# A change to a kernel

A Trainium2 kernel in raw Bass. Each change is traced through the code before it is run; then its result is given, and at the end why.

## The inputs

From the reference program:

~~~python
D_MODEL = 1024
BATCH = 1
SEQ = 512
DEPTH = 2
DEC_BATCH = 8
DEC_SEQ = 1
PAST_LEN = 512
PAGE_SIZE = 128
M_HEADS = 4
M_HEAD_DIM = 128
G_HEADS = 4
G_KEY_DIM = 64
G_VAL_DIM = 128
G_GATE_RANK = 16
G_GATE_TAU = 16.0
A_HEADS = 8
A_QK_DIM = 64
A_V_DIM = 128
CHUNK = 64
Q_BLOCK = 128
FFN_HIDDEN = 2816
CONV_WIDTH = 3
NORM_EPS = 1e-6
N_REC_LAYERS = (DEPTH + 1) // 2
N_ATT_LAYERS = DEPTH // 2
M_W = M_HEADS * M_HEAD_DIM
GK_W = G_HEADS * G_KEY_DIM
GV_W = G_HEADS * G_VAL_DIM
REC_IN_SIZES = (M_W, M_W, M_W, M_W, M_HEADS, M_HEADS, GK_W, GK_W, GV_W, GV_W, G_GATE_RANK)
REC_IN_W = sum(REC_IN_SIZES)
REC_OUT_W = M_W + GV_W
A_QK_W = A_HEADS * 2 * A_QK_DIM
A_V_W = A_HEADS * A_V_DIM
ATT_IN_W = 2 * A_QK_W + A_V_W
kernel_name = 'hybrid_mlstm_gla_diffattn_convffn_step'
~~~

The reference program's inputs, by name, type and shape:

~~~text
x_prompt: float32 [1, 512, 1024]
x_sample: float32 [8, 1, 1024]
state_mlstm_C: float32 [1, 8, 4, 128, 128]
state_mlstm_n: float32 [1, 8, 4, 128]
state_mlstm_m: float32 [1, 8, 4]
state_gla_S: float32 [1, 8, 4, 64, 128]
state_ffn_conv: float32 [2, 8, 2, 2816]
cache_k: float32 [1, 40, 128, 8, 128]
cache_v: float32 [1, 40, 128, 8, 128]
page_table: int32 [8, 4]
norm_mix_g: float32 [2, 1024]
norm_ffn_g: float32 [2, 1024]
rec_w_in: float32 [1, 1024, 3608]
rec_b_mgate: float32 [1, 8]
rec_w_gate_up: float32 [1, 16, 256]
rec_b_gate: float32 [1, 256]
rec_m_norm_g: float32 [1, 128]
rec_g_norm_g: float32 [1, 128]
rec_w_out: float32 [1, 1024, 1024]
att_w_in: float32 [1, 1024, 3072]
att_q_norm_g: float32 [1, 64]
att_k_norm_g: float32 [1, 64]
att_lambda_q1: float32 [1, 64]
att_lambda_k1: float32 [1, 64]
att_lambda_q2: float32 [1, 64]
att_lambda_k2: float32 [1, 64]
att_out_norm_g: float32 [1, 128]
att_w_out: float32 [1, 1024, 1024]
ffn_w_up: float32 [2, 1024, 2816]
ffn_w_gate: float32 [2, 1024, 2816]
ffn_conv_w: float32 [2, 3, 2816]
ffn_conv_b: float32 [2, 2816]
ffn_w_down: float32 [2, 2816, 1024]
~~~

## The kernel

This version passes the check below. Parts that the changes do not touch are left out, as marked.

~~~python
import math
from contextlib import ExitStack
import concourse.bass as bass
import numpy as np
from concourse import mybir
P = 128
D_MODEL, T, B = 1024, 512, 8
NT = T + B
HALF = NT // 2
KT = D_MODEL // P
M_HEADS, G_PAIRS, A_HEADS, A_QK = 4, 2, 8, 64
G_KEY = 64
FFN = 2816
FT = FFN // P
KD = FT // 2
PAGE, PAGES, POOL = 128, 4, 40
# ... lines 17 to 19 left out
LC_G = 128
NC_G = T // LC_G
BLK = 32
# ... lines 23 to 25 left out
NEG = -1e30
# ... lines 27 to 30 left out
RAW = 4
PHASES = [("rec_in", S_REC_IN, KT), ("rec_out", S_OUT, KT), ("ffn0", S_FFN, KT), ("down0", S_DOWN, KD),
          ("att_q", A_HEADS, KT), ("att_kv", 2 * A_HEADS, KT), ("att_out", S_OUT, KT), ("ffn1", S_FFN, KT), ("down1", S_DOWN, KD)]
FIRST_SLABS = [28, 0, 4, 8, 12]
HEAD_SLABS = [[13, 1, 5, 9, 24, 25], [14, 2, 6, 10, 26, 27], [15, 3, 7, 11, 16, 17], [18, 19, 20, 21, 22, 23]]
REC_TILES = FIRST_SLABS + sum(HEAD_SLABS, [])
PER_HEAD = len(HEAD_SLABS[0])
FIRST = {}
# ... lines 39 to 43 left out
PARAMS = [("g_mix0", KT), ("g_ffn0", KT), ("g_mix1", KT), ("g_ffn1", KT),
# ... lines 45 to 53 left out
    at, out = 0, {}
# ... lines 55 to 58 left out
class Steps:
    def __init__(self, sem, names):
        self.sem, self.names = sem, names.split()
        self.n = len(self.names)
    def at(self, name, r=0):
        return r * self.n + self.names.index(name) + 1
    def all(self, r):
        return r * self.n
def build(nc, a):
    F32, F32R, I32 = mybir.dt.float32, mybir.dt.float32r, mybir.dt.int32
    ALU, ACT, AX = mybir.AluOpType, mybir.ActivationFunctionType, mybir.AxisListType
    V, S, G, TE = nc.vector, nc.scalar, nc.gpsimd, nc.tensor
    ds = bass.ds
    ctx = ExitStack()
    with ctx:
        END = 229344
        def place(name, shape, dt=F32, at=None):
            size = 4 * int(np.prod(shape[1:]))
            size += -size % 32
            assert at[0] + size <= END, (name, at[0] + size)
            t = nc.alloc_sbuf_tensor_at(name, shape, dt, offset=at[0])
            at[0] += size
            return t
        def sem(name):
            return ctx.enter_context(nc.semaphore(name))
# ... lines 84 to 88 left out
        one = place("one", [P, 1], at=hold)
        conv_end = place("conv_end", [P, FT, 2 + B], at=hold)
        raw = place("raw", [P, RAW, KD * P], at=hold)
        w_hi = place("w_hi", [P, 2, KD * P], F32R, at=hold)
        w_lo = place("w_lo", [P, 2, KD * P], F32R, at=hold)
        pages_at = hold[0]
        k_pages = place("k_pages", [P, PAGES, D_MODEL], at=[pages_at])
# ... lines 96 to 100 left out
        at = [norm_at]
# ... lines 102 to 104 left out
        at = [region]
# ... lines 106 to 118 left out
        at = [work]
# ... lines 120 to 126 left out
        at = [work]
# ... lines 128 to 146 left out
        at = [region]
# ... lines 148 to 152 left out
        at = [region + 12 * NT * 4]
# ... lines 154 to 157 left out
        at = [rows_at]
# ... lines 159 to 161 left out
        at = [work]
# ... lines 163 to 171 left out
        at = [region]
# ... lines 173 to 180 left out
        at = [region]
        n_hi = place("n_hi", [P, KT, NT], F32R, at=at)
        n_lo = place("n_lo", [P, KT, NT], F32R, at=at)
        zq = place("zq", [P, A_HEADS, NT], at=at)
        catt = place("catt", [P, columns(CONSTS_ATT)[1]], at=at)
        ptab = place("ptab", [1, B * PAGES], I32, at=at)
        lam = place("lam", [P, 4], at=at)
        coef = place("coef", [P, 2], at=at)
        g_o2 = place("g_o2", [P, 1], at=at)
        qs = place("qs", [P, A_HEADS, B], at=at)
        ks = place("ks", [P, A_HEADS, B], at=at)
        vs = place("vs", [P, A_HEADS, B], at=at)
        qn = place("qn", [P, 2, NT], at=at)
        kn = place("kn", [P, 2, NT], at=at)
# ... lines 195 to 198 left out
        mx = place("mx", [P, 2, 2], at=at)
        sm = place("sm", [P, 2, 2], at=at)
        rs = place("rs", [P, 2, 2], at=at)
        s_sc = place("s_sc", [P, PAGES, 16], at=at)
        s_m = place("s_m", [P, 1], at=at)
        s_dm = place("s_dm", [P, 16], at=at)
        m_all = place("m_all", [P, B, 16], at=at)
        l_all = place("l_all", [P, B, 16], at=at)
        s_sum = place("s_sum", [P, 16], at=at)
        vn = place("vn", [P, NT], at=at)
        at_t = place("at_t", [P, 2, T], at=at)
        sq3 = place("sq3", [P, 3, NT], at=at)
# ... lines 211 to 219 stand in the diff
        o_rows = place("o_rows", [P, P], at=at)
        s_o = place("s_o", [P, 64], at=at)
        s_o2 = place("s_o2", [P, 64], at=at)
        s_r2 = place("s_r2", [P, 2, 64], at=at)
        ps = ctx.enter_context(nc.psum_tensor("ps", [P, 8, 512], F32))
        def p_(name, k=0, n=None):
            lo, hi = columns(PARAMS)[0][name]
            return par[:, lo + k:(hi if n is None else lo + k + n)]
        def c_(name):
            for table, t in ((CONSTS, cst), (CONSTS_REC, crec), (CONSTS_ATT, catt)):
                cols = columns(table)[0]
                if name in cols:
                    return t[:, cols[name][0]:cols[name][1]]
# ... lines 233 to 238 left out
        IDENT, ONES = c_("ident"), c_("ones")
# ... lines 240 to 244 left out
        crec_in, catt_in, ptab_in = sem("crec_in"), sem("catt_in"), sem("ptab_in")
# ... lines 246 to 259 left out
        nP = Steps(sem("norm_pe"), "sum")
        gtD = Steps(sem("gate_dve"), "f i neg lf b m lfm ms ri a nm r20 r21 r22 r23 s0 s1 s2 mo0")
        gtA = Steps(sem("gate_act"), "exp ln acol")
        gtP = Steps(sem("gate_pe"), "acol")
        mP = Steps(sem("mlstm_pe"), "bc0 bc1 bc2 bcs scores vtr ktr num0 st0 num1 st1 num2 st2 num3 st3 dens ssq")
        mA = Steps(sem("mlstm_act"), "ws wi en e kt vt abs abs_s sq lr rms")
        mD = Steps(sem("mlstm_dve"), "em qw ve p cn0 cn1 cn2 cn3 nend den rden h vw kw nw ns nq kv cs cq hs dn rd hs2 t mix")
        hA, hD = Steps(sem("mlstm_out_act"), "hi"), Steps(sem("mlstm_out_dve"), "lo")
# ... lines 268 to 273 left out
        fD = Steps(sem("ffn_dve"), "u t0 t1 s1 t2 s0 scaled prod lo")
        dA = Steps(sem("gla_decay_act"), "one same far near kend qe aend")
        dD = Steps(sem("gla_decay_dve"), "bc far near kend one qk_far qk_near kd qd")
        gP = Steps(sem("gla_pe"), "vt kdt nearA nearB far st vb oi os")
        gA = Steps(sem("gla_act"), "vt kdt far as diag osc")
        gD = Steps(sem("gla_dve"), "n16 n8 n4 n2 n1 n0 s0 s1 s2 s3 kv ss")
        gG = Steps(sem("gla_pool"), "dv sa")
        zG = Steps(sem("gla_zero"), "att")
        oP = Steps(sem("gla_out_pe"), "ssq0 ssq1")
        oA = Steps(sem("gla_out_act"), "sq0 sq1 lr0 rms0 lr1 rms1 hi0 hi1")
        oD = Steps(sem("gla_out_dve"), "tp0 t0 mix0 tp1 t1 mix1 lo0 lo1")
        small = Steps(sem("small"), "one eps")
        pads = Steps(sem("pads"), "pad")
        NEXT = "sqq lrq rq kr sqk vr lrk rk vt ssq ssk vtr qn kn"
# ... lines 288 to 304 stand in the diff
        past_out, past_in = sem("past_out"), sem("past_in")
        eA = Steps(sem("heads_act"), "hi0 hi1 hi2")
        eD = Steps(sem("heads_dve"), "lo0 lo1 lo2")
        block = ctx.enter_context(nc.Block())
        def wait(eng, steps, name, r=0):
            eng.wait_ge(steps.sem, steps.at(name, r))
        def is_a_wait(v):
            return not isinstance(v, int) or v > 0
        @block.sync
        def _(sp):
            def load_slab(name, nk, i, s):
# ... lines 316 to 320 left out
                sp.dma_start(raw[:, slot, 0:nk * P], a["w_" + name][4 * i + s]).then_inc(landed[slot], 16)
            def load_phase(name, groups):
                nk = dict((n, k) for n, _, k in PHASES)[name]
                first, end = groups
                if end - first <= 1:
                    for i in range(first, end):
# ... lines 327 to 348 left out
            def load_page(cache, buf, landed_, b, j, free=None):
                page = sp.value_load(ptab[0:1, ds(PAGES * b + j, 1)], min_val=0, max_val=POOL - 1)
# ... lines 351 to 392 left out
        def _(pe):
# ... lines 394 to 443 left out
            def slab_part(n, buf, ks, bank, hi=h_hi, lo=h_lo):
                if ks[0] == 0:
                    pe.wait_ge(lo_split, n + 1)
                for k in ks:
                    w = slice(k * P, (k + 1) * P)
                    for g in range(2):
                        for w_part, m_part in ((w_hi, hi), (w_hi, lo), (w_lo, hi)):
                            ins = TE.matmul(half(bank, g), w_part[:, buf, w], m_part[:, k, g * HALF:(g + 1) * HALF],
                                            start=k == 0 and w_part is w_hi and m_part is hi,
                                            stop=k == KT - 1 and w_part is w_lo)
                if KT - 1 in ks:
                    ins.then_inc(slab_done, 1)
# ... lines 456 to 474 left out
            for h in range(M_HEADS):
                q, k, v = z[:, h, :], z[:, 4 + h, :], z[:, 8 + h, :]
                first = len(FIRST_SLABS) + PER_HEAD * h
                def part(j, k0=0, k1=KT):
                    n = first + j
                    if k0 == 0:
                        pe.wait_ge(drained, n)
                    slab_part(n, n % 2, range(k0, k1), 2)
# ... lines 483 to 555 left out
            for p in range(G_PAIRS):
# ... lines 557 to 584 left out
                for c in range(NC_G):
                    for hh in range(2):
                        r = slice(64 * hh, 64 * hh + 64)
                        at_ = c * LC_G
# ... lines 589 to 635 left out
            out_ready = lambda k: (hD.sem, hD.at("lo")) if k < 4 else (oD.sem, oD.at(f"lo{k % 2}", (k - 4) // 2))
# ... lines 637 to 642 left out
            wait(pe, oD, "t1", G_PAIRS - 1)
# ... lines 644 to 650 left out
            project("att_q", A_HEADS, done=1, rooted=1)
            pe.wait_ge(catt_in, 16)
            HALVES = c_("ones_half")
# ... lines 654 to 657 left out
            def v_rows(steps):
                for c in range(4):
                    ins = TE.transpose(ps[:, 0, c * P:(c + 1) * P], vn[:, c * P:(c + 1) * P], IDENT)
                ins.then_inc(steps.sem, 1)
            slab = FIRST["att_kv"]
            pe.wait_ge(drained, FIRST["att_q"] + 5)
            pe.wait_ge(n_low, KT)
            slab_part(slab, slab % 2, range(KT // 2), 0, n_hi, n_lo)
            pe.wait_ge(drained, slab)
            wait(pe, lamD, "prod")
            TE.matmul(ps[:, 5, 0:2], ONES[0:64, :], lam[0:64, 0:2], start=True, stop=True).then_inc(lamP.sem, 1)
            wait(pe, bA, "sqs")
            TE.matmul(ps[:, 6, 0:64], HALVES, qs_r[:, :, :].rearrange("p h b -> p (h b)"), start=True,
                      stop=True).then_inc(bP.sem, 1)
            slab_part(slab, slab % 2, range(KT // 2, KT), 0, n_hi, n_lo)
# ... lines 673 to 681 stand in the diff
            def head(h, u, r_=None, first=False, last=False):
                sP_, sA_, sD_, r = (zP, zA, zD, 0) if last else (aP, aA, aD, h)
                n = FIRST["att_kv"] + 2 * (h + 1)
                bufs = (FIRST["att_kv"] % 2, (FIRST["att_kv"] + 1) % 2)
                def part(s, k0, k1):
                    if not last:
                        slab_part(n + s, bufs[s], range(k0, k1), 0, n_hi, n_lo)
                def scores(i):
# ... lines 690 to 696 stand in the diff
                    for c in range(i + 1):
                        ins = TE.transpose(ps[:, 4, c * P:(c + 1) * P], a_att[:, i % 2, c * P:(c + 1) * P], IDENT)
                    ins.then_inc(sP_.sem, 1)
                def values(i):
                    wait(pe, sA_, f"att{i}", r)
# ... lines 702 to 704 left out
                    ins.then_inc(sP_.sem, 1)
                if first:
                    wait(pe, bD, "kn")
                else:
                    wait(pe, aD, "kn", h - 1)
                scores(0)
                if first:
                    wait(pe, bA, "vt")
# ... lines 713 to 734 stand in the diff
                part(0, 4, 6)
                values(0)
                wait(pe, sA_, "ex1", r)
                scores(2)
                turn(1)
                part(0, 6, 8)
                values(1)
                wait(pe, sA_, "ex2", r)
                scores(3)
                turn(2)
                if not last:
                    wait(pe, sA_, "sqk", r)
                part(1, 0, 3)
                values(2)
                turn(3)
# ... lines 750 to 758 stand in the diff
                ins.then_inc(sP_.sem, 1)
                part(1, 6, 8)
                wait(pe, sD_, "dmx", r)
                TE.matmul(ps[:, 7, 0:16], ONES[0:16, :], s_dm[0:16, :], start=True, stop=True).then_inc(sP_.sem, 1)
                if not last:
                    wait(pe, sA_, "ex3", r)
                    sums(2, 1, sP_)
                wait(pe, sA_, "sqo", r)
                TE.matmul(ps[:, 4, :], ONES, sq3[:, 2, 0:T], start=True, stop=True).then_inc(sP_.sem, 1)
                if not last:
                    wait(pe, sA_, "vr", r)
                    v_rows(sP_)
                wait(pe, sA_, "se", r)
                wait(pe, sD_, "sub", r)
# ... lines 773 to 777 left out
                ins.then_inc(sP_.sem, 1)
                wait(pe, sD_, "ls", r)
                wait(pe, sA_, "ro", r)
                TE.matmul(ps[:, 4, 0:16], ONES, s_sum[:, :], start=True, stop=True).then_inc(sP_.sem, 1)
# ... lines 782 to 786 left out
            wait(pe, tD, "new1")
            TE.matmul(ps[:, 0, 0:P], ONES, s_new[:, :], start=True, stop=True).then_inc(tP.sem, 1)
# ... lines 789 to 839 left out
        def _(act):
# ... lines 841 to 913 left out
                        act.wait_ge(fD.sem, fD.at("s0", r))
                        S.activation(ge[:, :], cc[:, :], ACT.Gelu_apprx_tanh).then_inc(fA.sem, 1)
                    else:
                        act.wait_ge(fD.sem, fD.at("prod", r))
# ... lines 918 to 941 left out
            for h in range(M_HEADS):
                first = len(FIRST_SLABS) + PER_HEAD * h
# ... lines 944 to 983 left out
            def decays(p):
# ... lines 985 to 990 left out
                flat = lev[:, :, :].rearrange("p l t -> p (l t)")
# ... lines 992 to 1007 left out
            def scores(p):
                wait(act, gP, "far", p)
                wait(act, zG, "att")
                far = ps[:, 0:2, :].rearrange("p h (c t) -> p h c t", t=LC_G)
                for r, t in ((slice(0, 64), slice(64, 128)), (slice(0, 32), slice(32, 64)), (slice(64, 96), slice(96, 128))):
                    ins = S.copy(g_att[r, :, :, t], far[r, :, :, t])
                ins.then_inc(gA.sem, 1)
                S.activation(a_s[:, :], log_a[:, p, T:NT], ACT.Exp).then_inc(gA.sem, 1)
                wait(act, gD, "n0", p)
                for blk in range(4):
                    r = slice(blk * BLK, (blk + 1) * BLK)
                    ins = S.copy(g_att[r, :, :, r].rearrange("p h c t -> p (h c) t"),
                                 g_near[r, :, :, :].rearrange("p h c t -> p (h c) t"))
                ins.then_inc(gA.sem, 1)
# ... lines 1022 to 1029 left out
            def outputs(p, banks):
# ... lines 1031 to 1033 left out
                for hh in range(2):
                    wait(act, oD, f"mix{hh}", p)
                    S.copy(h_hi[:, 4 + 2 * p + hh, :], hn[:, hh, :]).then_inc(oA.sem, 1)
# ... lines 1037 to 1040 left out
            wait(act, mD, "mix", M_HEADS - 1)
            S.copy(h_hi[:, 0:4, :], z[:, 12:16, :]).then_inc(hA.sem, 1)
            scores(0)
# ... lines 1044 to 1047 left out
            scores(1)
# ... lines 1049 to 1057 left out
            S.preload_act_table_set(LN_EXP)
            wait(act, lamP, "sum")
            S.activation(lam[:, 2:4], ps[:, 5, 0:2], ACT.Exp).then_inc(lamA.sem, 1)
            def zq_of(h):
                return zq[:, h, :] if isinstance(h, int) else zq[:, ds(h, 1), :].rearrange("p o t -> p (o t)")
# ... lines 1063 to 1068 stand in the diff
            wait(act, bP, "ssq")
            rsqrt(two(rs3[:, 0, :]), pair(2), A_QK, bA, "lrq").then_inc(bA.sem, 1)
            act.wait_ge(slab_done, F_KV + 1)
# ... lines 1072 to 1077 stand in the diff
            wait(act, bP, "ssk")
            rsqrt(two(rs3[:, 1, :]), pair(4), A_QK, bA, "lrk").then_inc(bA.sem, 1)
            wait(act, bP, "vtr")
            S.copy(v_t2[:, 0, :, :].rearrange("p c v -> p (c v)"), ps[:, 0, :]).then_inc(bA.sem, 1)
# ... lines 1082 to 1091 stand in the diff
                    S.copy(at_t[:, k % 2, 0:(k + 1) * P], ps[:, 4, 0:(k + 1) * P]).then_inc(sA_.sem, 1)
# ... lines 1093 to 1102 stand in the diff
                copy_t(1)
                exps(2)
                if not last:
                    n0 = F_KV + 2 * (h + 1)
                    act.wait_ge(slab_done, n0 + 1)
                    S.copy(two(kraw[:, :]), pair(0)).then_inc(sA_.sem, 1)
                    S.activation(two(sq3[:, 1, :]), pair(0), ACT.Square).then_inc(sA_.sem, 1)
                    split("att_kv", i, 2 * (h0 + 2), KT)
                copy_t(2)
                exps(3)
                if last:
                    S.copy(n_hi[:, 0:4, 0:T], zq[:, 0:4, 0:T]).then_inc(eA.sem, 1)
                copy_t(3)
                if last:
                    S.copy(n_hi[:, 4:7, 0:T], zq[:, 4:7, 0:T]).then_inc(eA.sem, 1)
                wait(act, sP_, "v3", r)
                S.activation(sq3[:, 2, 0:T], ps[:, 5, :], ACT.Square).then_inc(sA_.sem, 1)
                if not last:
                    act.wait_ge(slab_done, n0 + 2)
                    act.wait_ge(vn_out, 16 * (h + 1))
                    wait(act, aG, "vs", h)
                    S.copy(two(vn[:, :]), pair(0)).then_inc(sA_.sem, 1)
# ... lines 1125 to 1131 stand in the diff
                wait(act, sP_, "sso", r)
                rsqrt(rs3[:, 2, 0:T], ps[:, 4, :], P, sA_, "lro", r).then_inc(sA_.sem, 1)
                if not last:
                    wait(act, sP_, "vtr", r)
                    S.copy(v_t2[:, 1 - u, :, :].rearrange("p c v -> p (c v)"), ps[:, 0, :]).then_inc(sA_.sem, 1)
                else:
                    wait(act, zD, "mix")
                    S.copy(n_hi[:, A_HEADS - 1, 0:T], zq[:, A_HEADS - 1, 0:T]).then_inc(eA.sem, 1)
                wait(act, sP_, "pv", r)
                if not (last or isinstance(h, int)) or h:
                    act.wait_ge(past_out, 16 * h)
                S.copy(o_row, ps[:, 6, 0:2 * P]).then_inc(sA_.sem, 1)
            head(0, 0, 0, 0)
            with act.Fori(0, (A_HEADS - 2) // 2) as i:
                for w in range(2):
# ... lines 1147 to 1154 stand in the diff
            rsqrt(s_r2[:, 1, :], ps[:, 6, 0:64], P, tA, "lr").then_inc(tA.sem, 1)
            wait(act, tD, "mix")
            S.copy(n_hi[:, :, T:NT], s_o2[:, :].rearrange("p (b h) -> p h b", b=B)).then_inc(tA.sem, 1)
            act.sem_inc(drained, 2 * A_HEADS)
            act.wait_ge(vn_out, 16 * A_HEADS)
# ... lines 1160 to 1163 left out
        def add_squares(eng, ops, r, c):
# ... lines 1165 to 1167 left out
            else:
                eng.wait_ge(summed, max(KT * r - 1, 0) + c)
                ops.tensor_tensor(ssum[:, :], ssum[:, :], sq[:, c % 2, :], ALU.add).then_inc(summed, 1)
        @block.vector
        def _(dve):
            def split(name, i, s, nk):
                n = FIRST[name] + s
                dve.wait_ge(hi_split, 4 * i + (n + 1))
                V.tensor_tensor(w_lo[:, n % 2, 0:nk * P], raw[:, n % RAW, 0:nk * P],
                                w_hi[:, n % 2, 0:nk * P].bitcast(F32), ALU.subtract).then_inc(lo_split, 1)
            def norm(gain):
                wait(dve, nA, "rms")
                def lo(c):
# ... lines 1181 to 1235 left out
            def ffn(layer):
                name = f"ffn{layer}"
                cw, cb, cs = (columns(PARAMS)[0][f"{n}{layer}"][0] for n in ("conv_w", "conv_b", "conv_s"))
                def drain(i, s):
# ... lines 1240 to 1255 left out
                        dve.wait_ge(fD.sem, fD.at("t0", r))
# ... lines 1257 to 1260 left out
                        dve.wait_ge(fD.sem, fD.at("s1", r))
# ... lines 1262 to 1265 left out
                    else:
# ... lines 1267 to 1271 left out
                        dve.wait_ge(fD.sem, fD.at("prod", r))
                        dve.sem_inc(drained, 2)
                        dve.wait_ge(fA.sem, fA.at("hi", r))
                        lo = a_lo[:, ds(m, 1), :] if not isinstance(m, int) else a_lo[:, m:m + 1, :]
# ... lines 1276 to 1302 left out
            V.tensor_tensor(r_s[:, 0:B], f_neg[:, T:NT], p_("m0")[0:4, :], ALU.add).then_inc(gtD.sem, 1)
# ... lines 1304 to 1323 left out
            def cols_(ap, n):
                return ap.unsqueeze(1).to_broadcast([P, n, ap.shape[1]])
            for h in range(M_HEADS):
# ... lines 1327 to 1346 left out
                flat = e_mat[:, :, :].rearrange("p c t -> p (c t)")
# ... lines 1348 to 1455 left out
            def near(p):
# ... lines 1457 to 1460 left out
                for n in range(len(NEAR) + 2):
                    if n % 3 == 0:
                        wait(dve, gP, "nearA" if n == 0 else "nearB", p)
                    part = ps[:, 3 + n // 3 * 2:5 + n // 3 * 2, (n % 3) * LC_G:(n % 3 + 1) * LC_G]
# ... lines 1465 to 1518 left out
            sample_states(1)
            outputs(1)
            walk(dve, "rec_out", split, out_drain("rec_out", 1, "g_ffn0", True))
            ffn(0)
# ... lines 1523 to 1528 stand in the diff
            V.tensor_scalar(lam[:, 0:1], lam[:, 0:1], LAM_INIT, None, ALU.add).then_inc(lamD.sem, 1)
            V.memset(coef[:, 0:1], 1.0).then_inc(lamD.sem, 1)
            wait(dve, lamD, "lam")
            V.tensor_copy(coef[:, 1:2], lam[:, 0:1]).then_inc(lamD.sem, 1)
            V.tensor_scalar(g_o2[:, :], p_("g_out"), 1.0 - LAM_INIT, None, ALU.mult).then_inc(lamD.sem, 1)
            dve.wait_ge(catt_in, 16)
# ... lines 1535 to 1544 stand in the diff
            wait(dve, bA, "rk")
            V.scalar_tensor_tensor(out=kn[:, 0, :], in0=kraw[:, :], scalar=p_("g_k"), in1=rs3[:, 1, :], op0=ALU.mult,
                                   op1=ALU.mult).then_inc(bD.sem, 1)
            def finish():
                V.memset(s_new[:, :], 0.0).then_inc(tD.sem, 1)
                wait(dve, aG, "vs", A_HEADS - 1)
                wait(dve, tD, "zero")
                for c in range(2):
                    g = slice(64 * c, 64 * c + 64)
                    V.tensor_tensor(s_new[g, :].rearrange("p (b h c) -> p b h c", b=B, c=2)[:, :, :, c],
                                    qs[g, :, :].rearrange("p h b -> p b h"), ks[g, :, :].rearrange("p h b -> p b h"),
                                    ALU.mult).then_inc(tD.sem, 1)
                for n, (start, end) in enumerate(((0, 4), (4, 7), (7, 8))):
                    wait(dve, eA, f"hi{n}")
                    V.tensor_tensor(n_lo[:, start:end, 0:T], zq[:, start:end, 0:T], n_hi[:, start:end, 0:T].bitcast(F32),
                                    ALU.subtract).then_inc(eD.sem, 1)
            def head(h, u, i, h0, last=False):
                sP_, sA_, sD_, r = (zP, zA, zD, 0) if last else (aP, aA, aD, h)
# ... lines 1563 to 1574 stand in the diff
                    wait(dve, sA_, f"ex{k}", r)
                    V.reciprocal(rs[:, b, :], sm[:, b, :]).then_inc(sD_.sem, 1)
                    wait(dve, sD_, f"r{k}", r)
                    V.tensor_tensor(rs[:, b, :], rs[:, b, :], coef[:, :], ALU.mult).then_inc(sD_.sem, 1)
                    wait(dve, sD_, f"rc{k}", r)
                    V.tensor_scalar(e_att[:, b, 1, w], e_att[:, b, 1, w], rs[:, b, 1:2], None, ALU.mult).then_inc(sD_.sem, 1)
                    wait(dve, sD_, f"e{k}", r)
                    if k >= 2:
                        wait(dve, sP_, f"t{k - 2}", r)
                    V.scalar_tensor_tensor(out=a_att[:, b, w], in0=e_att[:, b, 0, w], scalar=rs[:, b, 0:1],
# ... lines 1585 to 1624 stand in the diff
                V.tensor_tensor(s_sc[:, :, :], s_sc[:, :, :], cols_(ps[:, 7, 0:16], PAGES), ALU.subtract).then_inc(sD_.sem, 1)
                if not last:
                    split("att_kv", i, 2 * (h0 + 2) + 1, KT)
                wait(dve, sA_, "se", r)
                V.tensor_reduce(s_sum[:, :], s_sc[:, :, :].rearrange("p j k -> p k j"), AX.X, ALU.add).then_inc(sD_.sem, 1)
                if not last:
                    wait(dve, sA_, "rk", r)
                    if h0:
                        dve.wait_ge(kn_out, 16 * h)
                    V.scalar_tensor_tensor(out=kn[:, 1 - u, :], in0=kraw[:, :], scalar=p_("g_k"), in1=rs3[:, 1, :],
                                           op0=ALU.mult, op1=ALU.mult).then_inc(sD_.sem, 1)
                wait(dve, sA_, "ro", r)
                V.scalar_tensor_tensor(out=at_(zq, h, slice(0, T)), in0=ps[:, 5, :], scalar=g_o2[:, :], in1=rs3[:, 2, 0:T],
                                       op0=ALU.mult, op1=ALU.mult).then_inc(sD_.sem, 1)
                if last:
                    finish()
                wait(dve, sP_, "sum", r)
                V.tensor_copy(at_(l_all, h, slice(0, 16)), ps[:, 4, 0:16]).then_inc(sD_.sem, 1)
            head(0, 0, 0, 0)
            with dve.Fori(0, (A_HEADS - 2) // 2) as i:
                for w in range(2):
                    head(2 * i + (1 + w), 1 - w, i, 1 + w)
            head(A_HEADS - 1, 1, 0, A_HEADS - 1, last=True)
            m_, l_ = (t[:, :, :].rearrange("p b k -> p (b k)") for t in (m_all, l_all))
            new, w_past, w_new, m_both, total, out = (t[:, :] for t in s_w)
            def halves(t, c):
                return t.rearrange("p (k c) -> p k c", c=2)[:, :, c]
# ... lines 1652 to 1658 stand in the diff
            wait(dve, tA, "ex")
            V.tensor_tensor(total, l_, w_past, ALU.mult).then_inc(tD.sem, 1)
            wait(dve, tD, "l1")
            V.tensor_tensor(total, total, w_new, ALU.add).then_inc(tD.sem, 1)
            wait(dve, tD, "l2")
            V.reciprocal(total, total).then_inc(tD.sem, 1)
            V.tensor_tensor(new.rearrange("p (b h c) -> p b h c", b=B, c=2), w_new.rearrange("p (b h c) -> p b h c", b=B, c=2),
                            vs[:, :, :].rearrange("p h b -> p b h").unsqueeze(3).to_broadcast([P, B, A_HEADS, 2]),
                            ALU.mult).then_inc(tD.sem, 1)
            wait(dve, tP, "turn")
            V.tensor_tensor(out, ps[:, 1, 0:P], w_past, ALU.mult).then_inc(tD.sem, 1)
            wait(dve, tD, "o1")
            V.tensor_tensor(out, out, new, ALU.add).then_inc(tD.sem, 1)
            wait(dve, tD, "o2")
            V.tensor_tensor(out, out, total, ALU.mult).then_inc(tD.sem, 1)
            wait(dve, tD, "o3")
            V.tensor_scalar(s_o2[:, :], halves(out, 1), lam[:, 0:1], None, ALU.mult).then_inc(tD.sem, 1)
            wait(dve, tD, "c1")
            V.tensor_tensor(s_o[:, :], halves(out, 0), s_o2[:, :], ALU.subtract).then_inc(tD.sem, 1)
            wait(dve, tA, "rms")
            V.scalar_tensor_tensor(out=s_o2[:, :], in0=s_o[:, :], scalar=g_o2[:, :], in1=s_r2[:, 1, :], op0=ALU.mult,
                                   op1=ALU.mult).then_inc(tD.sem, 1)
            wait(dve, tA, "hi")
            V.tensor_tensor(n_lo[:, :, T:NT], s_o2[:, :].rearrange("p (b h) -> p h b", b=B), n_hi[:, :, T:NT].bitcast(F32),
                            ALU.subtract).then_inc(tD.sem, 1)
# ... lines 1684 to 1687 left out
        def _(pool):
            def times_rows(out, a_, row, n):
                return G.tensor_tensor(out, a_, row.unsqueeze(2).to_broadcast([P, B, n]), ALU.mult)
            def spread(out, row, n=B):
                return G.tensor_tensor(out, IDENT.unsqueeze(1).to_broadcast([P, n, P]),
                                       row.unsqueeze(2).to_broadcast([P, n, P]), ALU.mult)
# ... lines 1694 to 1734 left out
            for p in range(G_PAIRS):
# ... lines 1736 to 1742 left out
                if p == 0:
                    wait(pool, hD, "lo")
# ... lines 1745 to 1748 left out
                wait(pool, gD, "s3", p)
# ... lines 1750 to 1758 left out
            G.memset(ub[:, :, 0:2], 0.0).then_inc(pads.sem, 1)
            pool.wait_ge(fD.sem, fD.all(FT))
            pool.dma_start(a["o_conv"][0], conv_end[:, :, :]).then_inc(conv_out, 16)
            for c in range(KT):
# ... lines 1763 to 1775 stand in the diff
                    wait(pool, aD, "kn", h - 1)
                one_head = slice(h, h + 1) if isinstance(h, int) else ds(h, 1)
                G.tensor_copy(ks[:, one_head, :], kn[:, u:u + 1, T:NT]).then_inc(aG.sem, 1)
                pool.dma_start(a["o_k"][:, one_head, :], kn[:, u:u + 1, :]).then_inc(kn_out, 16)
                if first:
                    wait(pool, bA, "vr")
                else:
                    wait(pool, aA, "vr", h - 1)
                G.tensor_copy(vs[:, one_head, :], vn[:, T:NT].rearrange("p (o b) -> p o b", o=1)).then_inc(aG.sem, 1)
                pool.dma_start(a["o_v"][:, one_head, :], vn[:, :].rearrange("p (o t) -> p o t", o=1)).then_inc(vn_out, 16)
            head(0, 0, True)
# ... lines 1787 to 1793 stand in the diff
            pool.wait_ge(slab_done, FIRST["ffn1"])
            G.memset(ub[:, :, 0:2], 0.0).then_inc(pads.sem, 1)
            pool.wait_ge(fD.sem, fD.all(2 * FT))
            pool.dma_start(a["o_conv"][1], conv_end[:, :, :]).then_inc(conv_out, 16)
# ... lines 1798 to 1806 left out
            pool.wait_ge(kn_out, 16 * A_HEADS)
            pool.wait_ge(vn_out, 16 * A_HEADS)
# ... lines 1809 to 1816 left out
def rec_columns(w):
    last = np.zeros((w.shape[0], P), w.dtype)
    last[:, 0:4], last[:, 32:36], last[:, 64:80] = w[:, 2048:2052], w[:, 2052:2056], w[:, 3592:3608]
    return np.concatenate([w[:, 0:2048], w[:, 2056:3592], last], axis=1)
def constants():
    f = np.float32
    i = np.arange(P)
    before = (i[:, None] <= i[None, :])
    lo = i < 64
    causal_t = np.where(before, 0, NEG).astype(f)
# ... lines 1827 to 1829 left out
    at_, to_ = i[:, None] % BLK, np.arange(BLK)[None, :]
    near = [(at_ // (2 * m) == to_ // (2 * m)) & (at_ % (2 * m) < m) & (to_ % (2 * m) >= m) for m in NEAR + (1,)]
    near.append(at_ == to_)
    t = np.arange(T)
    cst = {"ident": np.eye(P), "ones": np.ones((P, P))}
# ... lines 1835 to 1841 stand in the diff
def kernel(**inputs):
    import concourse.bacc as bacc
    from concourse.bass_utils import run_bass_kernel_spmd
    v = {k: np.asarray(x) for k, x in inputs.items()}
    f = np.float32
# ... lines 1847 to 1852 left out
    cst, rec, att = constants()
# ... lines 1854 to 1876 left out
    att_kv = np.stack([att_in[A_HEADS:2 * A_HEADS], att_in[2 * A_HEADS:]], 1).reshape(2 * A_HEADS, P, D_MODEL)
    arrays = {
        "x": tokens, "cst": packed(CONSTS, cst), "crec": packed(CONSTS_REC, rec), "catt": packed(CONSTS_ATT, att),
        "par": packed(PARAMS, par),
        "w_rec_in": slabs(rec_columns(v["rec_w_in"][0]))[REC_TILES], "w_rec_out": slabs(v["rec_w_out"][0]),
        "w_att_q": att_in[:A_HEADS], "w_att_kv": np.concatenate([att_kv, slabs(v["att_w_out"][0])]),
# ... lines 1883 to 1886 left out
        "cache_k": v["cache_k"][0].reshape(POOL, PAGE, D_MODEL), "cache_v": v["cache_v"][0].reshape(POOL, PAGE, D_MODEL),
        "page_table": v["page_table"].reshape(1, B * PAGES),
    }
    outs = {"o_y": (P, KT, NT), "o_m": (4, 1 + B), "o_c": (P, M_HEADS, P), "o_cs": (P, M_HEADS, B, P),
            "o_n": (P, M_HEADS), "o_ns": (P, M_HEADS, B), "o_s": (P, G_PAIRS, P), "o_ss": (P, G_PAIRS, B, P),
            "o_k": (P, A_HEADS, NT), "o_v": (P, A_HEADS, NT), "o_conv": (2, P, FT, 2 + B), "o_conv_s1": (2, P, FT, B)}
    nc = bacc.Bacc("TRN2", target_bir_lowering=False, num_devices=1)
    aps = {}
    arrays = {n: np.ascontiguousarray(t) for n, t in arrays.items()}
    for n, t in arrays.items():
        aps[n] = nc.dram_tensor(f"in_{n}", t.shape, mybir.dt.from_np(t.dtype), kind="ExternalInput").ap()
# ... lines 1898 to 1903 stand in the diff
    o = {n: np.asarray(r[f"out_{n}"]) for n in outs}
    y = o["o_y"].transpose(2, 1, 0).reshape(NT, D_MODEL)
    k = o["o_k"].transpose(2, 1, 0)
    vv = o["o_v"].transpose(2, 1, 0)
    conv = o["o_conv"].transpose(0, 3, 2, 1).reshape(2, 2 + B, FFN)
    s1 = o["o_conv_s1"].transpose(0, 3, 2, 1).reshape(2, B, FFN)
    c = np.ascontiguousarray
    return (c(y[None, :T]), c(y[T:, None]),
# ... lines 1912 to 1917 left out
            c(conv[:, None, 0:2]), c(np.stack([s1, conv[:, 2:]], axis=2)))
~~~

## The check

Each version is built for the chip and then run in the instruction-level simulator with its race detector on. The run must end, and the outputs must be finite and agree with the reference within bounds. A version can fail by a data race, a semaphore race, a deadlock, NaN or inf, wrong values, a read of memory that it has not written, or a refusal by the build. The simulator fills memory that was never written with NaN and refuses most reads of bytes that still belong to an earlier tile.

## Change 1, to the kernel above

~~~diff
--- before.py
+++ after.py
@@ -211,9 +211,11 @@
         rs3 = place("rs3", [P, 3, NT], at=at)
         s_prod = place("s_prod", [P, D_MODEL], at=at)
         o_row = raw[:, 0, D_MODEL:D_MODEL + 2 * P]
-        qb = place("qb", [P, D_MODEL], at=at)
-        qd = place("qd", [P, A_HEADS, P], at=at)
-        qs_r, qs_t = (qd[:, n, 0:A_HEADS * B].rearrange("p (h b) -> p h b", b=B) for n in range(2))
+        qb = place("qb", [P, 2, D_MODEL], at=at)
+        g_qn = place("g_qn", [P, 1], at=at)
+        qs_r, qs_t = (raw[:, 1, D_MODEL + n * 64:D_MODEL + (n + 1) * 64].rearrange("p (h b) -> p h b", b=B) for n in range(2))
+        q_turned = raw[0:64, 2, D_MODEL:D_MODEL + P]
+        ident_r, mask_r = (w_hi[:, n, D_MODEL:D_MODEL + P] for n in range(2))
         at = [pages_at]
         s_new = place("s_new", [P, P], at=at)
         s_w = [place(f"s_w{i}", [P, P], at=at) for i in range(6)]
@@ -288,17 +290,18 @@
         def both(engine, names):
             last = " ".join(n for n in names.split() if n not in NEXT.split())
             return Steps(sem("att_" + engine), names), Steps(sem("last_" + engine), last)
-        aP, zP = both("pe", "s0 qb s1 ssq t0 v0 s2 t1 v1 s3 t2 v2 t3 v3 st mb ssk sso vtr pv sum")
-        aA, zA = both("act", "sqq ex0 qb att0 ex1 lrq rq att1 ex2 kr sqk att2 ex3 att3 sqo vr se lrk rk lro ro vt orow")
-        aD, zD = both("dve", "m0 x0 nx0 r0 rc0 e0 a0 m1 x1 nx1 mul0 r1 rc1 e1 a1 red0 m2 x2 nx2 mul1 r2 rc2 e2 a2 red1 "
-                      "m3 x3 nx3 mul2 r3 rc3 e3 a3 red2 mul3 red3 smax dmx qn msv sub ls kn mix lall")
-        aG = Steps(sem("att_pool"), "qd ks vs")
-        bP = Steps(sem("first_pe"), "sqs ssq ssk vtr")
-        bA = Steps(sem("first_act"), "sqs lrs rqs sqq lrq rq kr sqk vr lrk rk vt")
+        aP, zP = both("pe", "s0 s1 ssq t0 v0 s2 t1 v1 s3 t2 v2 t3 v3 st mb ssk sso vtr pv sum")
+        aA, zA = both("act", "sqq ex0 ex1 att0 lrq rq att1 ex2 kr sqk att2 ex3 att3 sqo vr se lrk rk lro ro vt orow")
+        aD, zD = both("dve", "x0 mul0 r0 rc0 e0 a0 x1 red0 r1 rc1 e1 a1 mul1 x2 red1 r2 rc2 e2 a2 mul2 "
+                      "x3 red2 r3 rc3 e3 a3 mul3 red3 smax dmx qn msv sub ls kn mix lall")
+        aG = Steps(sem("att_pool"), "ks vs")
+        q_out, q_in = sem("q_out"), sem("q_in")
+        bP = Steps(sem("first_pe"), "sqs ssq turn ssk vtr")
+        bA = Steps(sem("first_act"), "sqs mask lrs rqs sqq lrq rq kr sqk turned vr lrk rk vt")
         bD = Steps(sem("first_dve"), "qs qn kn")
         lamP = Steps(sem("lam_pe"), "sum")
         lamA = Steps(sem("lam_act"), "exp")
-        lamD = Steps(sem("lam_dve"), "prod sub lam c0 c1 go")
+        lamD = Steps(sem("lam_dve"), "prod gq sub lam c0 c1 go")
         tP = Steps(sem("soft_pe"), "new turn ssq")
         tA = Steps(sem("soft_act"), "ex sq lr rms hi")
         tD = Steps(sem("soft_dve"), "zero new0 new1 newc mt d1 d2 l1 l2 r v1 o1 o2 o3 c1 a mix lo")
@@ -673,9 +676,12 @@
             wait(pe, bA, "sqq")
             sums(2, 0, bP)
             wait(pe, bA, "rqs")
-            slab_part(slab + 1, (slab + 1) % 2, range(KT), 6, n_hi, n_lo)
-            wait(pe, bA, "sqk")
+            slab_part(slab + 1, (slab + 1) % 2, range(KT // 2), 6, n_hi, n_lo)
+            wait(pe, bD, "qs")
             wait(pe, lamA, "exp")
+            TE.transpose(ps[0:64, 5, 0:P], qs[:, :, :].rearrange("p h b -> p (h b)"), IDENT).then_inc(bP.sem, 1)
+            slab_part(slab + 1, (slab + 1) % 2, range(KT // 2, KT), 6, n_hi, n_lo)
+            wait(pe, bA, "turned")
             sums(4, 1, bP)
             wait(pe, bA, "vr")
             v_rows(bP)
@@ -690,7 +696,9 @@
                     for c in range(2):
                         g = slice(64 * c, 64 * c + 64)
                         ins = TE.matmul(ps[:, 2 + c, 0:(i + 1) * P], qn[g, u, i * P:(i + 1) * P],
-                                        kn[g, u, 0:(i + 1) * P], start=True, stop=True)
+                                        kn[g, u, 0:(i + 1) * P], start=True, stop=False)
+                    for c in range(2):
+                        ins = TE.matmul(ps[:, 2 + c, i * P:(i + 1) * P], ident_r, mask_r, start=False, stop=True)
                     ins.then_inc(sP_.sem, 1)
                 def turn(i):
                     wait(pe, sD_, f"a{i}", r)
@@ -713,22 +721,13 @@
                 else:
                     wait(pe, aA, "vt", h - 1)
                 part(0, 0, 2)
-                if first:
-                    wait(pe, bA, "rqs")
-                    wait(pe, aG, "qd", 0)
-                else:
+                wait(pe, sA_, "ex0", r)
+                scores(1)
+                part(0, 2, 4)
+                if not first:
                     wait(pe, aA, "orow", h - 1)
                     wait(pe, aD, "lall", h - 1)
-                    wait(pe, aG, "qd", h)
-                for g in range(2):
-                    ins = TE.matmul(ps[:, 6 + g, :], ONES, qd[:, 4 * g:4 * g + 4, :].rearrange("p h k -> p (h k)"),
-                                    start=True, stop=True)
-                ins.then_inc(sP_.sem, 1)
-                part(0, 2, 4)
-                wait(pe, sA_, "ex0", r)
-                scores(1)
                 if not last:
-                    wait(pe, sA_, "qb", r)
                     wait(pe, sA_, "sqq", r)
                     sums(6, 0, sP_)
                 turn(0)
@@ -750,9 +749,7 @@
                 part(1, 3, 6)
                 values(3)
                 wait(pe, sD_, "red3", r)
-                if last:
-                    wait(pe, sA_, "qb", r)
-                else:
+                if not last:
                     wait(pe, sA_, "rq", r)
                 for j in range(PAGES):
                     ins = TE.transpose(ps[0:16, 6, j * P:(j + 1) * P], s_sc[:, j, :], IDENT)
@@ -1063,6 +1060,9 @@
             F_KV = FIRST["att_kv"]
             act.wait_ge(drained, F_KV)
             S.activation(qs_r[:, :, :], zq[:, :, T:NT], ACT.Square).then_inc(bA.sem, 1)
+            act.wait_ge(catt_in, 16)
+            S.copy(ident_r, IDENT)
+            S.copy(mask_r, c_("causal")).then_inc(bA.sem, 1)
             wait(act, bP, "sqs")
             rsqrt(qs_t[:, :, :].rearrange("p h b -> p (h b)"), ps[:, 6, 0:64], A_QK, bA, "lrs").then_inc(bA.sem, 1)
             S.activation(sq3[:, 0, :], zq[:, 0, :], ACT.Square).then_inc(bA.sem, 1)
@@ -1072,6 +1072,8 @@
             S.copy(two(kraw[:, :]), pair(0)).then_inc(bA.sem, 1)
             S.activation(two(sq3[:, 1, :]), pair(0), ACT.Square).then_inc(bA.sem, 1)
             split("att_kv", 0, 2, KT)
+            wait(act, bP, "turn")
+            S.copy(q_turned, ps[0:64, 5, 0:P]).then_inc(bA.sem, 1)
             act.wait_ge(slab_done, F_KV + 2)
             S.copy(two(vn[:, :]), pair(6)).then_inc(bA.sem, 1)
             split("att_kv", 0, 3, KT)
@@ -1082,10 +1084,10 @@
             def head(h, u, i, h0, last=False):
                 sP_, sA_, sD_, r = (zP, zA, zD, 0) if last else (aP, aA, aD, h)
                 def exps(k):
-                    wait(act, sD_, f"nx{k}", r)
+                    wait(act, sD_, f"x{k}", r)
                     for c in range(2):
                         ins = S.activation(e_att[:, k % 2, c, 0:(k + 1) * P], ps[:, 2 + c, 0:(k + 1) * P], ACT.Exp,
-                                           bias=mx[:, k % 2, c:c + 1], scale=A_QK ** -0.5, accum_out=sm[:, k % 2, c:c + 1])
+                                           bias=mx[:, k % 2, c:c + 1], scale=-1.0, accum_out=sm[:, k % 2, c:c + 1])
                     ins.then_inc(sA_.sem, 1)
                 def copy_t(k):
                     wait(act, sP_, f"t{k}", r)
@@ -1093,10 +1095,8 @@
                 if not last:
                     S.activation(sq3[:, 0, :], zq_of(h + 1), ACT.Square).then_inc(sA_.sem, 1)
                 exps(0)
-                wait(act, sP_, "qb", r)
-                S.copy(qb[:, :].rearrange("p (n k) -> p n k", n=2), ps[:, 6:8, :]).then_inc(sA_.sem, 1)
+                exps(1)
                 copy_t(0)
-                exps(1)
                 if not last:
                     wait(act, sP_, "ssq", r)
                     rsqrt(two(rs3[:, 0, :]), pair(6), A_QK, sA_, "lrq", r).then_inc(sA_.sem, 1)
@@ -1125,7 +1125,7 @@
                     split("att_kv", i, 2 * (h0 + 2) + 1, KT)
                 wait(act, sD_, "sub", r)
                 flat = s_sc[:, :, :].rearrange("p j k -> p (j k)")
-                S.activation(flat, flat, ACT.Exp, scale=A_QK ** -0.5).then_inc(sA_.sem, 1)
+                S.activation(flat, flat, ACT.Exp, scale=-1.0).then_inc(sA_.sem, 1)
                 if not last:
                     wait(act, sP_, "ssk", r)
                     rsqrt(two(rs3[:, 1, :]), pair(2), A_QK, sA_, "lrk", r).then_inc(sA_.sem, 1)
@@ -1147,8 +1147,8 @@
                     head(2 * i + (1 + w), 1 - w, i, 1 + w)
             head(A_HEADS - 1, 1, 0, A_HEADS - 1, last=True)
             wait(act, tD, "d2")
-            S.activation(s_w[1][:, :], s_w[1][:, :], ACT.Exp, scale=A_QK ** -0.5)
-            S.activation(s_w[2][:, :], s_w[2][:, :], ACT.Exp, scale=A_QK ** -0.5).then_inc(tA.sem, 1)
+            S.activation(s_w[1][:, :], s_w[1][:, :], ACT.Exp, scale=-1.0)
+            S.activation(s_w[2][:, :], s_w[2][:, :], ACT.Exp, scale=-1.0).then_inc(tA.sem, 1)
             wait(act, tD, "a")
             S.activation(s_r2[:, 0, :], s_o[:, :], ACT.Square).then_inc(tA.sem, 1)
             wait(act, tP, "ssq")
@@ -1523,6 +1523,7 @@
             walk(dve, "down0", split, down_drain("down0", 2, "g_mix1"))
             walk(dve, "att_q", split, q_drain)
             V.tensor_tensor(lam[0:64, 0:2], p_("lam_q")[0:64, :], p_("lam_k")[0:64, :], ALU.mult).then_inc(lamD.sem, 1)
+            V.tensor_scalar(g_qn[:, :], p_("g_q"), -(A_QK ** -0.5), None, ALU.mult).then_inc(lamD.sem, 1)
             wait(dve, lamA, "exp")
             V.tensor_tensor(lam[:, 0:1], lam[:, 2:3], lam[:, 3:4], ALU.subtract).then_inc(lamD.sem, 1)
             wait(dve, lamD, "sub")
@@ -1535,10 +1536,11 @@
             def at_(t, h, w=slice(0, NT)):
                 return t[:, h, w] if isinstance(h, int) else t[:, ds(h, 1), w].rearrange("p o t -> p (o t)")
             wait(dve, bA, "rqs")
-            V.scalar_tensor_tensor(out=qs[:, :, :], in0=zq[:, :, T:NT], scalar=p_("g_q"), in1=qs_t[:, :, :], op0=ALU.mult,
+            wait(dve, lamD, "gq")
+            V.scalar_tensor_tensor(out=qs[:, :, :], in0=zq[:, :, T:NT], scalar=g_qn[:, :], in1=qs_t[:, :, :], op0=ALU.mult,
                                    op1=ALU.mult).then_inc(bD.sem, 1)
             wait(dve, bA, "rq")
-            V.scalar_tensor_tensor(out=qn[:, 0, :], in0=zq[:, 0, :], scalar=p_("g_q"), in1=rs3[:, 0, :], op0=ALU.mult,
+            V.scalar_tensor_tensor(out=qn[:, 0, :], in0=zq[:, 0, :], scalar=g_qn[:, :], in1=rs3[:, 0, :], op0=ALU.mult,
                                    op1=ALU.mult).then_inc(bD.sem, 1)
             split("att_kv", 0, 2, KT)
             split("att_kv", 0, 3, KT)
@@ -1563,12 +1565,7 @@
                 def stats(k):
                     wait(dve, sP_, f"s{k}", r)
                     s = ps[:, 2:4, :]
-                    V.tensor_tensor(s[:, :, k * P:(k + 1) * P], s[:, :, k * P:(k + 1) * P], cols_(c_("causal"), 2),
-                                    ALU.add).then_inc(sD_.sem, 1)
-                    wait(dve, sD_, f"m{k}", r)
-                    V.tensor_reduce(mx[:, k % 2, :], s[:, :, 0:(k + 1) * P], AX.X, ALU.max).then_inc(sD_.sem, 1)
-                    wait(dve, sD_, f"x{k}", r)
-                    V.tensor_scalar(mx[:, k % 2, :], mx[:, k % 2, :], -(A_QK ** -0.5), None, ALU.mult).then_inc(sD_.sem, 1)
+                    V.tensor_reduce(mx[:, k % 2, :], s[:, :, 0:(k + 1) * P], AX.X, ALU.min).then_inc(sD_.sem, 1)
                 def combine(k):
                     b = k % 2
                     w = slice(0, (k + 1) * P)
@@ -1585,40 +1582,40 @@
                                            in1=e_att[:, b, 1, w], op0=ALU.mult, op1=ALU.subtract).then_inc(sD_.sem, 1)
                 def page(j):
                     if j == 0:
-                        wait(dve, sA_, "qb", r)
+                        dve.wait_ge(q_in, 16 * h + 16)
                     else:
                         wait(dve, sD_, f"red{j - 1}", r)
                     dve.wait_ge(k_in[j], 16 * h + 16)
-                    V.tensor_tensor(s_prod[:, :], k_pages[:, j, :], qb[:, :], ALU.mult).then_inc(sD_.sem, 1)
+                    V.tensor_tensor(s_prod[:, :], k_pages[:, j, :], qb[:, u, :], ALU.mult).then_inc(sD_.sem, 1)
                 def scores(j):
                     wait(dve, sD_, f"mul{j}", r)
                     V.tensor_reduce(s_sc[:, j, :], s_prod[:, :].rearrange("p (h d) -> p h d", d=A_QK), AX.X,
                                     ALU.add).then_inc(sD_.sem, 1)
                 stats(0)
+                page(0)
                 combine(0)
                 stats(1)
-                page(0)
+                scores(0)
                 combine(1)
-                scores(0)
+                page(1)
                 stats(2)
-                page(1)
+                scores(1)
                 combine(2)
-                scores(1)
+                page(2)
                 stats(3)
-                page(2)
+                scores(2)
                 combine(3)
-                scores(2)
                 page(3)
                 scores(3)
                 if not last:
                     split("att_kv", i, 2 * (h0 + 2), KT)
                 wait(dve, sP_, "st", r)
-                V.tensor_reduce(s_m[0:16, :], ps[0:16, 6, :], AX.X, ALU.max).then_inc(sD_.sem, 1)
+                V.tensor_reduce(s_m[0:16, :], ps[0:16, 6, :], AX.X, ALU.min).then_inc(sD_.sem, 1)
                 wait(dve, sD_, "smax", r)
                 V.tensor_scalar(s_dm[0:16, :], IDENT[0:16, 0:16], s_m[0:16, :], None, ALU.mult).then_inc(sD_.sem, 1)
                 if not last:
                     wait(dve, sA_, "rq", r)
-                    V.scalar_tensor_tensor(out=qn[:, 1 - u, :], in0=at_(zq, h + 1), scalar=p_("g_q"), in1=rs3[:, 0, :],
+                    V.scalar_tensor_tensor(out=qn[:, 1 - u, :], in0=at_(zq, h + 1), scalar=g_qn[:, :], in1=rs3[:, 0, :],
                                            op0=ALU.mult, op1=ALU.mult).then_inc(sD_.sem, 1)
                 wait(dve, sP_, "mb", r)
                 V.tensor_copy(at_(m_all, h, slice(0, 16)), ps[:, 7, 0:16]).then_inc(sD_.sem, 1)
@@ -1652,7 +1649,7 @@
             wait(dve, tP, "new")
             V.tensor_copy(new, ps[:, 0, 0:P]).then_inc(tD.sem, 1)
             wait(dve, tD, "newc")
-            V.tensor_tensor(m_both, m_, new, ALU.max).then_inc(tD.sem, 1)
+            V.tensor_tensor(m_both, m_, new, ALU.min).then_inc(tD.sem, 1)
             wait(dve, tD, "mt")
             V.tensor_tensor(w_past, m_, m_both, ALU.subtract).then_inc(tD.sem, 1)
             V.tensor_tensor(w_new, new, m_both, ALU.subtract).then_inc(tD.sem, 1)
@@ -1763,13 +1760,21 @@
                 add_squares(pool, G, 2, c)
             pool.wait_ge(slab_done, FIRST["att_q"])
             pool.dma_start(catt[:, :], a["catt"]).then_inc(catt_in, 16)
-            def head(h, u, first=False):
+            def head(h, u, first=False, last=False):
+                def query_row(b, to):
+                    one = slice(b, b + 1) if isinstance(b, int) else ds(b, 1)
+                    pool.dma_start(qb[:, to, :].rearrange("p (h k) -> p h k", k=P),
+                                   a["q_rows"][:, one, :].rearrange("h o k -> o h k").to_broadcast([P, A_HEADS, P]))\
+                        .then_inc(q_in, 16)
                 if first:
-                    wait(pool, bD, "qs")
-                else:
-                    wait(pool, aP, "qb", h - 1)
-                row = qs[:, :, h] if isinstance(h, int) else qs[:, :, ds(h, 1)].rearrange("p h o -> p (h o)")
-                spread(qd[:, :, :], row, A_HEADS).then_inc(aG.sem, 1)
+                    wait(pool, bA, "turned")
+                    pool.dma_start(a["q_rows"].rearrange("h b k -> (h b) k"), q_turned).then_inc(q_out, 16)
+                    pool.wait_ge(q_out, 16)
+                    query_row(0, 0)
+                    query_row(1, 1)
+                elif not last:
+                    wait(pool, aD, "mul3", h - 1)
+                    query_row(h + 1, 1 - u)
                 if first:
                     wait(pool, bD, "kn")
                 else:
@@ -1787,7 +1792,7 @@
             with pool.Fori(0, (A_HEADS - 2) // 2) as i:
                 for w in range(2):
                     head(2 * i + (1 + w), 1 - w)
-            head(A_HEADS - 1, 1)
+            head(A_HEADS - 1, 1, last=True)
             pool.wait_ge(kn_out, 16 * A_HEADS)
             for c in range(KT):
                 add_squares(pool, G, 3, c)
@@ -1835,7 +1840,7 @@
     rec = {"causal_T": causal_t, "ones_lo": np.tile(lo, (P, 1)), "ones_hi": np.tile(~lo, (P, 1)),
            "sel_head": sel.reshape(P, -1), "near": np.concatenate(near, axis=1),
            "reset_m": np.tile(t % LC_M != 0, (P, 1))}
-    att = {"causal": causal_t.T, "ones_half": lo[:, None] == lo[None, :]}
+    att = {"causal": -causal_t.T, "ones_half": lo[:, None] == lo[None, :]}
     return cst, rec, att
 def packed(table, parts):
     return np.ascontiguousarray(np.concatenate([np.asarray(parts[n], np.float32) for n, _ in table], axis=1))
@@ -1898,6 +1903,7 @@
     for n, shape in outs.items():
         aps[n] = nc.dram_tensor(f"out_{n}", shape, mybir.dt.float32, kind="ExternalOutput").ap()
     aps["rows"] = nc.dram_tensor("rows", (M_HEADS, 2, B, P), mybir.dt.float32, kind="Internal").ap()
+    aps["q_rows"] = nc.dram_tensor("q_rows", (A_HEADS, B, P), mybir.dt.float32, kind="Internal").ap()
     aps["past"] = nc.dram_tensor("past", (B, P, 2 * P), mybir.dt.float32, kind="Internal").ap()
     build(nc, aps)
     r = run_bass_kernel_spmd(nc, [{f"in_{n}": t for n, t in arrays.items()}], core_ids=[0]).results[0]
~~~

### Trace

1. The hunks, in order.
- Buffers: `qb` becomes `[P, 2, D_MODEL]`, `qd` goes and `g_qn` is new. `qs_r` and `qs_t` move to columns from 1024 of `raw` slot 1, and the new `q_turned` takes columns from 1024 of slot 2. `ident_r` and `mask_r` take columns 1024:1152 of `w_hi` slots 0 and 1.
- Step lists: `qb`, `m*`, `nx*` and pool `qd` go. `gq`, `mask`, `turned`, `turn`, `q_out` and `q_in` come.
- PE prologue: slab 2 is halved, with a transpose into bank 5.
- PE head: the mask is added by matmul in banks 2 and 3, the `qb` matmuls go, and `scores(1)` moves up.
- ACT: mask copies, a turned copy, `exps(1)` earlier, scale -1.
- DVE: a `g_qn` write, min instead of max, page work reordered.
- Pool: `query_row` DMAs replace `spread`.
- Host: the causal constant is negated and DRAM `q_rows` is added.

2. Space. `qd` held 8*128*4 = 4096 bytes, and `qb` grows by 4096. `g_qn` pads to 32, so the net growth is 32 bytes. The total cannot be formed because the region base is left out.

3. Is `raw` beyond column 1024 free? A row has 11*128 = 1408 columns. Slots 1 and 2 use 1024:1152, and `o_row` is in slot 0. The att phases have nk = 8, so loads and splits touch 0:1024. The down0 users ended before `act.wait_ge(drained, F_KV)`. Down1 loads come only after ffn1 slabs, past all of attention. Disjoint.

4. Are `ident_r` and `mask_r` ready and stable? ACT writes both after `drained` reaches F_KV, so PE has finished down0's reads of those columns, and `catt_in` is waited for. PE waits for `rqs`, a later count than `mask`, before any `scores`. ACT is strict FIFO by the Trainium skill's TensorE page, and the second copy carries the increment. The splits write only 0:1024. Both operands are F32R. This closes.

5. The mask matmul. For i=0, `start=True` covers columns 0:128 of bank 2, then of bank 3. The identity matmul then adds at 0:128. For i=3, the first covers 0:512 and the second 384:512. The bits were set by the first write of each bank, so the second adds, as the PSUM page states. Bank 3's start clears only bank 3. At i=3, columns 0:384 never see `stop=True`; the PSUM page says that flag has no effect on hardware. The first matmuls use rows 0:64 and 64:128 and the identity uses all 128. The page reports collisions between different row tiles of one tiling mode; this pair changes the tile size, a case it does not measure. The TensorE page states matmuls start and end in program order. Some doubt remains, though no printed failure.

6. Values. `g_qn` is -1/8 times the gain, so scores are -(qk)/8, with +1e30 where masked. In the identity product, 0*1e30 is 0 and 1*1e30 stays finite. `mx` is the minimum. `exp(-s + mx)` has its argument at most 0, and masked entries give exp(-1e30) = 0. The past scores use the same negative query: `s_m` is a minimum, `sub` gives nonnegative values, exp scale -1. `s_new` uses `qs`, so `m_both` by min and the two exps with -1.0 agree. All maxima were changed.

7. DVE counts. The code issues x0, mul0, r0 rc0 e0 a0, x1, red0, r1..a1, mul1, x2, red1, r2..a2, mul2, x3, red2, r3..a3, mul3, red3. The list is identical. `page(1)` waits for red0 and `scores(1)` for mul1. `mx[0]` is rewritten at x2, after combine(0) waited for ex0. Head h+1's mul0 overwrites `s_prod` after waits on later counts than red3.

8. ACT and PE counts. ACT: sqq ex0 ex1 att0 lrq rq att1 ex2 kr sqk att2 ex3 att3 and so on, matching. PE: s0 s1 ssq t0 v0 s2, matching; the last lists drop the NEXT names consistently. First lists: ACT sqs, mask, lrs, rqs, sqq, lrq, rq, kr, sqk, turned, vr, lrk, rk, vt; PE sqs, ssq, turn, ssk, vtr. `lamD` has prod, gq, sub, lam, c0, c1, go in code order.

9. Can `exps(1)` before `copy_t(0)` hang? It waits for x1, which needs s1 and a0. PE issues s1 after ex0, before `turn(0)`. No cycle. `scores(1)` overwrites banks 2 and 3 after ex0, which itself followed x0.

10. Banks 4 to 7 after the `qb` matmuls leave. PE still waits for `orow` and `lall` of h-1 before `sums(6, 0)` and `turn(0)`, the last head included. `st` in bank 6 follows `rq`, which follows the read of ssq. In the last head no ssq is written. In head 0 `vr` and `vt` were waited for. Closed.

11. The transpose in bank 5. `lamA exp` precedes it, so the lam sums are read. `sums(4, 1)` waits for `turned`, which is past sqk. The half slab accumulates in banks 6 and 7, untouched. PE waits for `qs`, which needs only rqs and gq; DVE's preceding `exp` and `catt_in` waits do not depend on this transpose. No cycle.

12. `query_row`. Column h*8+b becomes row h*8+b, written to `(h b) k`. `q_out` is waited for before the reads. The destination h*128+k matches the cache row. The old spread used `qs[:, :, h]`, so iteration h is sample h. Head 0 sends rows 0 and 1 to slots 0 and 1. Head 1 (u=1), after mul3 of head 0, sends row 2 to slot 0. Head 6 sends row 7 to slot 1 after mul3 of head 5. Head 7 sends none. Slots match `qb[:, u, :]`.

13. Is `q_in` safe with two DMAs in flight? Rows 0 and 1 are issued back to back, each adding 16, and DVE takes `q_in >= 16`. The DMA page warns that mixed engine increments could fill this on silicon before row 0 has fully landed. What will the check do with it? The unchanged `kn_out` bears on that. ACT waits for `aG vs` of h before `vr`, and DVE's `kn_out >= 16 * h` follows `rk`, so K DMA h is already issued while DMA h-1 may still run. That version passes the detector with two same-semaphore DMAs of the Pool queue pending and a buffer reused on the wait. `q_in` has the same queue and form. The silicon hazard is real; it points to C only if the detector separates the two cases.

14. Page 0 now waits before combine(0). `k_in[0]` of head h rests on SP lines left out. Row h was sent no later than pool head h-1 (rows 0 and 1 in head 0), and Pool's waits in front of it are only for steps that come before head h, so `q_in` forms no cycle. `aG` now has two increments per head, and ks, vs fit.

15. Forecast. Counts, banks, signs and slots agree. The riskiest access is DVE's read of `qb[:, u, :]` under the shared `q_in`, closed in the check's terms by `dve.wait_ge(q_in, 16 * h + 16)` with both DMAs on one Pool queue. Behind it stand the mixed-row mask accumulation and the 32 bytes. A pass is expected, with a semaphore race as the main alternative.

Verdict before the run: it passes the check (chance of passing: 76 in 100).

### Result

The version failed with a semaphore race.

~~~text
SemaphoreRace: DVE (I-9474) waits for semaphore $182 q_in >= 16, which can be met by Pool (I-10646) (incremented it to 16) and also by Pool (I-10647) (incremented it to 32): on hardware the wait may pass after either.
~~~

## Trying a fix

Step 13 found it: I-10646 and I-10647 are the two starting `query_row` DMAs, both adding 16 to `q_in` ($182), and DVE's first wait counts either. The patch takes it that each `qb` slot needs its own semaphore, counted in steps of two heads.

~~~diff
--- before.py
+++ after.py
@@ -296,5 +296,5 @@
                       "x3 red2 r3 rc3 e3 a3 mul3 red3 smax dmx qn msv sub ls kn mix lall")
         aG = Steps(sem("att_pool"), "ks vs")
-        q_out, q_in = sem("q_out"), sem("q_in")
+        q_out, q_in = sem("q_out"), [sem(f"q_in{n}") for n in range(2)]
         bP = Steps(sem("first_pe"), "sqs ssq turn ssk vtr")
         bA = Steps(sem("first_act"), "sqs mask lrs rqs sqq lrq rq kr sqk turned vr lrk rk vt")
@@ -1583,5 +1583,5 @@
                 def page(j):
                     if j == 0:
-                        dve.wait_ge(q_in, 16 * h + 16)
+                        dve.wait_ge(q_in[u], 16 * (i + h0 // 2) + 16)
                     else:
                         wait(dve, sD_, f"red{j - 1}", r)
@@ -1766,5 +1766,5 @@
                     pool.dma_start(qb[:, to, :].rearrange("p (h k) -> p h k", k=P),
                                    a["q_rows"][:, one, :].rearrange("h o k -> o h k").to_broadcast([P, A_HEADS, P]))\
-                        .then_inc(q_in, 16)
+                        .then_inc(q_in[to], 16)
                 if first:
                     wait(pool, bA, "turned")
~~~

Slot `u` is used by every second head, and `i + h0 // 2` gives 0, 0, 1, 1, up to 3 for heads 0 to 7. A slot's next DMA follows `mul3`, which follows DVE's wait on its previous one, so no uncounted increment can meet a wait. One more semaphore is needed. The mixed-row mask accumulation, or another fault hidden by this one, remains the larger risk. Chance of passing: 80 in 100.

The patched version passed the check.

The run confirms that the race is gone; the mask accumulation and the 32 added bytes also passed, though the patched version was not run on a chip. It cures the fault, keeps both the prefetch and its overlap, and spends one more semaphore. "each `qb` slot needs its own semaphore" is too strong: Pool could instead wait for row h's full count before issuing row h+1, at the price of that overlap.

## Why change 1 failed

An uncounted increment is safe for a `wait_ge` when it is ordered after the wait or after the increments that the wait counted; row 1's here is neither. The Trainium skill's DMA page shows the harm: early engine completions of the next DMA can fill the count, so `mul0` may read stale partitions on a chip. Before the change no DMA filled `qb`: ACT copied it from PSUM, and DVE waited on ACT's step `qb`.

The trace in hindsight. Step 13 reached the right pair and the right page warning. It then set them aside because `kn_out` has "the same queue and form", assuming that K DMA h-1 may still run once K DMA h is issued. Printed lines refute that. In head h-1, ACT runs `act.wait_ge(vn_out, 16 * (h + 1))`, there a wait for 16 * h, before `vr` and `rk`. DVE's `kn` follows `rk`, and Pool waits for `kn` of h-1 before it issues K DMA h. V DMA h-1 was issued after K DMA h-1, and a Pool DMA posts on all 16 engines with strongly ordered increments. Full `vn_out` thus means that K DMA h-1 has counted too, so K DMA h is ordered after every increment that DVE's `kn_out` wait counts.

Tracing what Pool had waited for before each `query_row` would have shown no such guard. Step 15 called the access "closed" by the very wait in question, with the DMAs "on one Pool queue". Queue order does not stop one engine from posting for row 1 before another posts for row 0.

To carry over. When several DMAs add to one semaphore, check at each wait whether the next DMA may already be issued before the counted ones have finished; if so, use one semaphore per slot, or hold the next DMA back until the counted increments have arrived. Before borrowing safety from a similar existing wait, trace the waits that stand in front of it and in front of the DMAs that it counts.
